# A change to a kernel

A Trainium2 kernel in Tile. Each change is traced through the code before it is run; then its result is given, and at the end why.

## The inputs

From the reference program:

~~~python
D_MODEL = 1024
BATCH = 1
SEQ = 512
DEPTH = 1
CHUNK = 64
QUERY_BLOCK = 128
HEAD_DIM = 64
SB_HEADS = 8
RW_HEADS = 8
BRANCH_WIDTH = 512
N_BRANCHES = 2
DECAY_LORA = 64
ICLR_LORA = 64
GATE_LORA = 160
D_FF = 2816
CONV_WIDTH = 3
NORM_EPS = 1e-6
GN_EPS = 64e-5
SB_COLS = 3 * BRANCH_WIDTH
RW_COLS = 3 * BRANCH_WIDTH + DECAY_LORA + ICLR_LORA + GATE_LORA
GATE_COLS = N_BRANCHES * D_MODEL
IN_COLS = SB_COLS + RW_COLS + GATE_COLS
kernel_name = "stickbreak_rwkv7_gated_hybrid"
_drawn_inputs = setup_inputs
def setup_inputs(seed: int = 0) -> dict:
    key = jax.random.key(seed)
    ks = jax.random.split(key, 26)
    L = DEPTH
    def nrm(k, shape, scale):
        return scale * jax.random.normal(k, shape, jnp.float32)
    def gain(k, shape):
        return 1.0 + 0.02 * jax.random.normal(k, shape, jnp.float32)
    return {
        "x": jax.random.normal(ks[0], (BATCH, SEQ, D_MODEL), jnp.float32),
        "attn_norm_g": gain(ks[1], (L, D_MODEL)),
        "w_in": nrm(ks[2], (L, D_MODEL, IN_COLS), D_MODEL ** -0.5),
        "q_norm_g": gain(ks[3], (L, HEAD_DIM)),
        "k_norm_g": gain(ks[4], (L, HEAD_DIM)),
        "rwkv_shift_mu": jax.random.uniform(ks[5], (L, RW_COLS), jnp.float32),
        "decay_base": jax.random.uniform(ks[6], (L, BRANCH_WIDTH), jnp.float32, minval=-6.0, maxval=1.0),
        "decay_up": nrm(ks[7], (L, DECAY_LORA, BRANCH_WIDTH), 0.5 * DECAY_LORA ** -0.5),
        "iclr_base": jax.random.uniform(ks[8], (L, BRANCH_WIDTH), jnp.float32, minval=-1.0, maxval=1.0),
        "iclr_up": nrm(ks[9], (L, ICLR_LORA, BRANCH_WIDTH), 0.5 * ICLR_LORA ** -0.5),
        "out_gate_up": nrm(ks[10], (L, GATE_LORA, BRANCH_WIDTH), GATE_LORA ** -0.5),
        "key_k": 0.85 + 0.02 * jax.random.normal(ks[11], (L, BRANCH_WIDTH), jnp.float32),
        "key_a": gain(ks[12], (L, BRANCH_WIDTH)),
        "bonus_rk": nrm(ks[13], (L, RW_HEADS, HEAD_DIM), 0.1),
        "group_norm_w": gain(ks[14], (L, BRANCH_WIDTH)),
        "group_norm_b": nrm(ks[15], (L, BRANCH_WIDTH), 0.02),
        "branch_gate_b": nrm(ks[16], (L, N_BRANCHES, D_MODEL), 0.02),
        "w_branch": nrm(ks[17], (L, N_BRANCHES, BRANCH_WIDTH, D_MODEL), BRANCH_WIDTH ** -0.5),
        "w_out": nrm(ks[18], (L, D_MODEL, D_MODEL), D_MODEL ** -0.5),
        "ffn_norm_g": gain(ks[19], (L, D_MODEL)),
        "w_ffn_up": nrm(ks[20], (L, D_MODEL, 2 * D_FF), D_MODEL ** -0.5),
        "ffn_conv_w": nrm(ks[21], (L, CONV_WIDTH, 2 * D_FF), CONV_WIDTH ** -0.5),
        "ffn_conv_b": nrm(ks[22], (L, 2 * D_FF), 0.02),
        "w_ffn_down": nrm(ks[23], (L, D_FF, D_MODEL), D_FF ** -0.5),
    }
def setup_inputs(seed=0):
    import zlib
    import numpy as np
    out = dict(_drawn_inputs(seed))
    spreads = {}
    factors = {'attn_norm_g': 3.549,
     'q_norm_g': 200.0,
     'k_norm_g': 200.0,
     'decay_up': 7.688,
     'key_k': 200.0,
     'key_a': 8.0,
     'group_norm_w': 185.15,
     'group_norm_b': 191.933,
     'branch_gate_b': 8.0,
     'ffn_norm_g': 21.847,
     'ffn_conv_b': 22.493}
    for name, (base, spread) in spreads.items():
        noise = np.random.default_rng([zlib.crc32(name.encode()), seed]).standard_normal(out[name].shape)
        drawn = base * np.exp(spread * noise) if base else spread * noise
        out[name] = __import__('jax').numpy.asarray(drawn.astype(out[name].dtype))
    for name, factor in factors.items():
        out[name] = (out[name] * factor).astype(out[name].dtype)
    return out
~~~

## The kernel

This version passes the check below. Parts that the changes do not touch are left out, as marked.

~~~python
import math
from contextlib import ExitStack
import concourse.bass as bass
import concourse.tile as tile
from concourse import mybir
from concourse._compat import with_exitstack
F32 = mybir.dt.float32
F32R = mybir.dt.float32r
BF16 = mybir.dt.bfloat16
AF = mybir.ActivationFunctionType
ALU = mybir.AluOpType
PSUM = bass.MemoryType.PSUM
DRAM = bass.MemoryType.DRAM
P = 128
D = 1024
T = 512
KT = D // P
BW = 512
DFF = 2816
NFF = DFF // P
SBC = 3 * BW
RWC = 3 * BW + 64 + 64 + 160
GOFF = SBC + RWC
CH = 64
NC = T // CH
GAM = math.exp(-0.5)
NORM_EPS = 1e-6
GN_EPS = 64e-5
NEG = -1.0e30
_SPEC = [("ag", 8), ("fg", 8), ("mu", 15), ("db", 4), ("ib", 4), ("keyk", 4), ("keya", 4), ("rk", 4),
         ("gw", 4), ("gb", 4), ("bg", 16), ("cw0", 44), ("cw1", 44), ("cw2", 44), ("cb", 44),
         ("qg", 1), ("kg", 1)]
VOFF = {}
_o = 0
for _n, _w in _SPEC:
    VOFF[_n] = _o
    _o += _w
NVEC = _o
_ORDER = mybir.DependencyInfo(mybir.DependencyClass.NoSync, mybir.DependencyReason.DATA)
SET_LE = "natural_log_exp_and_others"
SET_SG = "sigmoid_and_others"
SET_SI = "silu_and_others"
@with_exitstack
def hybrid_block(ctx: ExitStack, tc: tile.TileContext, xT, w_in, vecs, decay_up, iclr_up, out_gate_up,
                 w_branch, w_out, w_up, w_down, out):
    nc = tc.nc
    V, A, G, PE = nc.vector, nc.scalar, nc.gpsimd, nc.tensor
    class Rec:
        first = None
        def matmul(self, *a, **k):
            i = nc.tensor.matmul(*a, **k)
            self.first = self.first or i.ins.name
            return i
        def transpose(self, *a, **k):
            i = nc.tensor.transpose(*a, **k)
            self.first = self.first or i.ins.name
            return i
    PE = Rec()
    state = {"load": None, "members": [], "funcs": ()}
    def load_set(name, funcs):
        ld = A.preload_act_table_set(name)
        for m in state["members"]:
            tc.add_manual_dep(ld.ins, m.name, _ORDER, reason="table set order")
        state["load"], state["members"], state["funcs"] = ld, [], funcs
    def act(o, i, func, **kw):
        ins = A.activation(o, i, func, **kw)
        if func in (AF.Exp, AF.Ln, AF.Sigmoid, AF.Tanh, AF.Silu):
            assert func in state["funcs"], func
            tc.add_manual_dep(ins.ins, state["load"].ins.name, _ORDER, reason="table set order")
            state["members"].append(ins.ins)
        return ins
    pin = lambda i: i
    def f(ap):
        return ap.bitcast(F32)
    cpool = ctx.enter_context(tc.tile_pool(name="const", bufs=1))
    keep = ctx.enter_context(tc.tile_pool(name="keep", bufs=1))
    wpool = ctx.enter_context(tc.tile_pool(name="w", bufs=2))
    dram = ctx.enter_context(tc.tile_pool(name="dram", bufs=2, space=DRAM))
    gdram = ctx.enter_context(tc.tile_pool(name="gdram", bufs=1, space=DRAM))
    psd = ctx.enter_context(tc.tile_pool(name="psd", bufs=2, space=PSUM))
    vec = cpool.tile([P, NVEC], F32, name="vec")
    A.dma_start(vec, vecs)
    ident = cpool.tile([P, P], F32, name="ident")
    ones = cpool.tile([P, P], F32, name="ones")
    bor = cpool.tile([P, P], F32R, name="bor")
    cenr = cpool.tile([P, P], F32R, name="cenr")
    id2 = cpool.tile([P, CH], F32, name="id2")
    maskq = cpool.tile([P, P], F32, name="maskq")
    ntri = cpool.tile([P, P], F32R, name="ntri")
    none_ = cpool.tile([P, P], F32R, name="none")
    idb = cpool.tile([P, P], BF16, name="idb")
    mskb = cpool.tile([P, P], BF16, name="mskb")
    rst = cpool.tile([P, T], F32, name="rst")
    eps_n = cpool.tile([P, 1], F32, name="eps_n")
    eps_g = cpool.tile([P, 1], F32, name="eps_g")
    tmpc = keep.tile([P, P], F32, tag="rs2", name="tmpc")
    V.memset(ones, 1.0)
    V.memset(eps_n, NORM_EPS)
    V.memset(eps_g, GN_EPS)
    G.memset(ident, 0.0)
    G.affine_select(out=ident, in_=ident, compare_op=ALU.not_equal, fill=1.0, base=0,
                    pattern=[[-1, P]], channel_multiplier=1)
    bo = keep.tile([P, P], F32, tag="rs2", name="bo")
    V.memset(bo, 0.0)
    V.memset(bo[0:64, 0:64], 1.0)
    V.memset(bo[64:128, 64:128], 1.0)
    V.scalar_tensor_tensor(cenr, bo, -1.0 / 64.0, ident, op0=ALU.mult, op1=ALU.add)
    V.tensor_copy(bor, bo)
    V.tensor_copy(id2[0:64], ident[0:64, 0:64])
    V.tensor_copy(id2[64:128], ident[64:128, 64:128])
    V.memset(maskq, 1.0)
    for half in range(2):
        rows = slice(64 * half, 64 * half + 64)
        G.affine_select(out=maskq[rows, 0:64], in_=maskq[rows, 0:64], compare_op=ALU.is_ge, fill=0.0,
                        base=0, pattern=[[1, 64]], channel_multiplier=-1)
        G.affine_select(out=maskq[rows, 64:128], in_=maskq[rows, 64:128], compare_op=ALU.is_gt, fill=0.0,
                        base=0, pattern=[[1, 64]], channel_multiplier=-1)
    V.memset(tmpc, -1.0)
    V.tensor_copy(none_, tmpc)
    G.affine_select(out=tmpc, in_=tmpc, compare_op=ALU.is_ge, fill=0.0, base=0,
                    pattern=[[-1, P]], channel_multiplier=1)
    V.tensor_copy(ntri, tmpc)
    V.tensor_copy(idb, ident)
    mz = keep.tile([P, P], F32, tag="rs2", name="mz")
    V.memset(mz, 0.0)
    G.affine_select(out=mz, in_=mz, compare_op=ALU.is_gt, fill=NEG, base=0,
                    pattern=[[1, P]], channel_multiplier=-1)
    V.tensor_copy(mskb, mz)
    V.memset(rst, 1.0)
    V.memset(rst.rearrange("p (c t) -> p c t", t=CH)[:, :, CH - 1 : CH], 0.0)
    def vcol(n, i=0, w=1):
        return vec[:, VOFF[n] + i : VOFF[n] + i + w]
    mu1 = cpool.tile([P, 15], F32, name="mu1")
    V.tensor_scalar(mu1, vcol("mu", 0, 15), -1.0, 1.0, op0=ALU.mult, op1=ALU.add)
    ndb = cpool.tile([P, 8], F32, name="ndb")
    V.tensor_scalar(ndb, vcol("db", 0, 8), -1.0, None, op0=ALU.mult)
    ka1 = cpool.tile([P, 4], F32, name="ka1")
    V.tensor_scalar(ka1, vcol("keya", 0, 4), -1.0, 1.0, op0=ALU.mult, op1=ALU.add)
    qg8 = cpool.tile([P, 1], F32, name="qg8")
    V.tensor_scalar(qg8, vcol("qg"), 0.125, None, op0=ALU.mult)
    lup = cpool.tile([P, BW], F32, name="lup")
    ogu0 = cpool.tile([P, BW], F32, name="ogu0")
    TTG = cpool.tile([P, 16, 64], F32, name="TTG")
    TT = TTG[0:64]
    gl1 = TTG[96:128, 0:8].rearrange("p a b -> p (a b)")
    ogu1 = TTG[96:128, 8:16].rearrange("p a b -> p (a b)")
    A.dma_start(lup[0:64], decay_up)
    A.dma_start(lup[64:128], iclr_up)
    A.dma_start(ogu0, out_gate_up[0:128])
    A.dma_start(ogu1, out_gate_up[128:160])
    def load_w(src, nk):
        raw = wpool.tile([P, KT, P], F32, tag="wraw", name="wraw")
        nc.sync.dma_start(raw[:, 0:nk], src.rearrange("(k p) c -> p k c", p=P))
        hi = wpool.tile([P, KT, P], F32R, tag="whi", name="whi")
        lo = wpool.tile([P, KT, P], F32R, tag="wlo", name="wlo")
        A.copy(hi[:, 0:nk], raw[:, 0:nk])
        E = G if state.get("pool") else V
        E.tensor_tensor(lo[:, 0:nk], raw[:, 0:nk], f(hi[:, 0:nk]), op=ALU.subtract)
        return hi, lo
    def split(hi, lo, src):
        A.copy(hi, src)
        V.tensor_tensor(lo, src, f(hi), op=ALU.subtract)
    def mm3(ps, w, acts, first=True, last=True):
        hi, lo = w
        n = len(acts)
        for k, (ah, al) in enumerate(acts):
            PE.matmul(ps, hi[:, k, :], ah, start=(first and k == 0), stop=False)
            PE.matmul(ps, hi[:, k, :], al, start=False, stop=False)
            PE.matmul(ps, lo[:, k, :], ah, start=False, stop=(last and k == n - 1))
    def bank(pool=None, tag="pd"):
        return (pool or psd).tile([P, T], F32, tag=tag, name=tag)
    hhi = keep.tile([P, KT, T], F32R, tag="hhi", name="hhi")
    hlo = keep.tile([P, KT, T], F32R, tag="hlo", name="hlo")
    load_set(SET_LE, (AF.Exp, AF.Ln))
    def inv_rms_bcast(rs, tmp, tiles, pool):
        acc = pool.tile([P, T], F32, tag="ssa", name="ssa")
        for k, t_ in enumerate(tiles):
            if k == 0:
                act(acc, t_, AF.Square)
            else:
                sq = pool.tile([P, T], F32, tag="ssq", name="ssq", bufs=2)
                act(sq, t_, AF.Square)
                V.tensor_tensor(acc, acc, sq, op=ALU.add)
        ps = bank()
        PE.matmul(ps, ones, acc, start=True, stop=True)
        act(tmp, ps, AF.Ln, scale=1.0 / D, bias=eps_n)
        act(rs, tmp, AF.Exp, scale=-0.5)
    h_acts = [(hhi[:, k], hlo[:, k]) for k in range(KT)]
    def f32r_pair(pool, tag):
        if tag == "wt":
            return tuple(pool.tile([P, T], F32R, tag=tag, name=tag + x, bufs=2) for x in "hl")
        return tuple(pool.tile([P, T], F32R, tag=tag + x, name=tag + x) for x in "hl")
    def blk2(ps, mat, hi, lo):
        PE.matmul(ps, mat, hi, start=True, stop=False)
        PE.matmul(ps, mat, lo, start=False, stop=True)
    def sumsq(ps, src, sq, pool, tag, **kw):
        hi, lo = f32r_pair(pool, tag)
        act(hi, src, AF.Square, **kw)
        act(sq, src, AF.Square, **kw)
        V.tensor_tensor(lo, sq, f(hi), op=ALU.subtract)
        blk2(ps, bor, hi, lo)
    def shift_evac(dst, ps, mi, n=P):
        act(dst[0:n], ps[0:n], AF.Identity, scale=mu1[0:n, mi : mi + 1])
        V.scalar_tensor_tensor(dst[0:n, 1:T], ps[0:n, 0 : T - 1], vcol("mu", mi)[0:n], dst[0:n, 1:T],
                               op0=ALU.mult, op1=ALU.add)
    wal = keep.tile([P, T], F32, tag="rs2", name="wal")
    gl0 = cpool.tile([P, T], F32, name="gl0")
    RW0 = SBC
    LR0 = RW0 + 3 * BW
    with tc.tile_pool(name="p0", bufs=1) as p0, tc.tile_pool(name="ps0", bufs=1, space=PSUM) as ps0, \
            tc.manual_schedule(engines={mybir.EngineType.PE}):
        xt = p0.tile([P, KT, T], F32, name="xt")
        xv = xT.rearrange("(k p) t -> p k t", p=P)
        for k in range(0, KT, 2):
            nc.sync.dma_start(xt[:, k : k + 2], xv[:, k : k + 2])
            if k == 0:
                w0 = load_w(w_in[:, LR0 : LR0 + P], KT)
        w1 = load_w(w_in[:, LR0 + P : LR0 + 2 * P], KT)
        gw = p0.tile([P, KT, 32], F32, name="gw")
        nc.sync.dma_start(gw, w_in[:, LR0 + 2 * P : LR0 + 2 * P + 32].rearrange("(k p) c -> p k c", p=P))
        w2 = p0.tile([P, KT, 64], F32R, name="w2")
        xh = p0.tile([P, KT, T], F32R, name="xh")
        xl = p0.tile([P, KT, T], F32R, name="xl")
        rs = p0.tile([P, T], F32, name="rs")
        acc = p0.tile([P, T], F32, name="acc")
        pl0, pl1, pl2 = bank(), bank(), bank(ps0, "pl2")
        for k in range(KT):
            act(xh[:, k], xt[:, k], AF.Identity, scale=vcol("ag", k))
            V.scalar_tensor_tensor(xl[:, k], xt[:, k], vcol("ag", k), f(xh[:, k]), op0=ALU.mult, op1=ALU.subtract)
            if k == 0:
                act(acc, xt[:, k], AF.Square)
            else:
                sq = p0.tile([P, T], F32, tag="sq", name="sq", bufs=2)
                act(sq, xt[:, k], AF.Square)
                V.tensor_tensor(acc, acc, sq, op=ALU.add)
            mm3(pl0, (w0[0][:, k : k + 1], w0[1][:, k : k + 1]), [(xh[:, k], xl[:, k])], first=(k == 0),
                last=(k == KT - 1))
        A.copy(w2[:, :, 0:32], gw)
        V.tensor_tensor(w2[:, :, 32:64], gw, f(w2[:, :, 0:32]), op=ALU.subtract)
        for k in range(KT):
            mm3(pl1, (w1[0][:, k : k + 1], w1[1][:, k : k + 1]), [(xh[:, k], xl[:, k])], first=(k == 0),
                last=(k == KT - 1))
            if k == 1:
                pn = bank(ps0, "pn")
                PE.matmul(pn, ones, acc, start=True, stop=True)
        act(rs, pn, AF.Ln, scale=1.0 / D, bias=eps_n)
        act(rs, rs, AF.Exp, scale=-0.5)
        load_set(SET_SG, (AF.Sigmoid, AF.Tanh))
        for k in range(KT):
            PE.matmul(pl2[0:64], w2[:, k], xh[:, k], start=(k == 0), stop=False, skip_group_check=True)
            PE.matmul(pl2[0:32], w2[:, k, 0:32], xl[:, k], start=False, stop=(k == KT - 1), skip_group_check=True)
        def lr_evac(dst, ps, mi, n=P):
            y = p0.tile([P, T], F32, tag="y", name="y", bufs=2)
            V.tensor_tensor(y[0:n], ps[0:n], rs[0:n], op=ALU.mult)
            shift_evac(dst, y, mi, n)
        lr_evac(wal, pl0, 12)
        act(wal[0:64], wal[0:64], AF.Tanh)
        lr_evac(gl0, pl1, 13)
        act(gl0, gl0, AF.Sigmoid)
        for k in range(KT):
            hr = p0.tile([P, T], F32, tag="hr", name="hr", bufs=3)
            V.scalar_tensor_tensor(hr, xt[:, k], vcol("ag", k), rs, op0=ALU.mult, op1=ALU.mult)
            split(hhi[:, k], hlo[:, k], hr)
        y2 = p0.tile([32, T], F32, name="y2")
        A.copy(y2, pl2[32:64])
        V.tensor_tensor(y2, y2, pl2[0:32], op=ALU.add)
        lr_evac(gl1, y2, 14, 32)
        act(gl1, gl1, AF.Sigmoid)
    load_set(SET_LE, (AF.Exp, AF.Ln))
    o_sb = [keep.tile([P, T], F32, tag=f"o{i}", name=f"o{i}") for i in range(4)]
    o_rw = [keep.tile([P, T], F32, tag=f"o{i + 4}", name=f"o{i + 4}") for i in range(4)]
    ph1 = ExitStack()
    state["pool"] = True
    atp = ph1.enter_context(tc.tile_pool(name="at", bufs=1))
    rwp = ph1.enter_context(tc.tile_pool(name="rw", bufs=1))
    psr = ph1.enter_context(tc.tile_pool(name="psr", bufs=3, space=PSUM))
    psz = ph1.enter_context(tc.tile_pool(name="psz", bufs=2, space=PSUM))
    pso = ph1.enter_context(tc.tile_pool(name="pso", bufs=1, space=PSUM))
    G.memset(TT[32:64, :, 0:32], 0.0)
    def tmp(i):
        return rwp.tile([P, T], F32, tag=f"t{i}", name=f"t{i}")
    def c3(a):
        return a.rearrange("p (c t) -> p c t", t=CH)
    def rbank():
        return bank(psr, "pr")
    RD = [dict() for _ in range(4)]
    AD = [dict() for _ in range(4)]
    def evac_rw(p, which, ps):
        d = RD[p]
        if which == "k":
            d["k"] = tmp(0)
            shift_evac(d["k"], ps, 4 + p)
        elif which == "r":
            d["r"] = tmp(1)
            shift_evac(d["r"], ps, p)
        else:
            ARV = rwp.tile([P, NC, 3, CH], F32, tag="ARV", name="ARV", bufs=2)
            vv, pvc, mv = ARV[:, :, 2, :], c3(ps), vcol("mu", 8 + p)
            act(vv, pvc, AF.Identity, scale=mu1[:, 8 + p : 9 + p])
            V.scalar_tensor_tensor(vv[:, :, 1:CH], pvc[:, :, 0 : CH - 1], mv, vv[:, :, 1:CH],
                                   op0=ALU.mult, op1=ALU.add)
            V.scalar_tensor_tensor(vv[:, 1:NC, 0:1], pvc[:, 0 : NC - 1, CH - 1 : CH], mv, vv[:, 1:NC, 0:1],
                                   op0=ALU.mult, op1=ALU.add)
            d["ARV"] = ARV
    def evac_at(p, which, ps):
        if which == "v":
            t_ = atp.tile([P, T], F32, tag="e", name="vT", bufs=2)
        else:
            t_ = atp.tile([P, T], F32, tag="raw" + which, name="raw" + which)
        A.copy(t_, ps)
        AD[p][which] = t_
    def rw_stream(p):
        d = RD[p]
        yield ("after", f"prep{p - 1}")
        sic = []
        for j, bn in ((0, "db"), (1, "ib")):
            pl = rbank()
            PE.matmul(pl, lup[64 * j : 64 * j + 64, p * P : (p + 1) * P], wal[64 * j : 64 * j + 64, :],
                      start=True, stop=True)
            e = tmp(4 + j)
            act(e, pl, AF.Abs, bias=vcol(bn, p))
            act(e, e, AF.Exp, scale=-1.0)
            act(e, e, AF.Ln, bias=1.0)
            V.scalar_tensor_tensor(e, pl, ndb[:, 4 * j + p : 4 * j + p + 1], e, op0=ALU.min, op1=ALU.subtract)
            act(e, e, AF.Exp, bias=vcol(bn, p))
            sic.append(e)
            yield (854, 2000)
        s, ic = sic
        c = tmp(2)
        V.tensor_tensor_scan(c[:, ::-1], rst[:, ::-1], s[:, ::-1], 0.0, op0=ALU.mult, op1=ALU.add)
        fx = tmp(3)
        V.tensor_tensor(fx, c, s, op=ALU.subtract)
        GC = rwp.tile([P, NC, 1], F32, tag="GC", name="GC", bufs=2)
        act(GC, c3(c)[:, :, 0:1], AF.Exp, scale=-GAM)
        yield ("after", f"k{p}")
        k = d["k"]
        kk = s
        sh, sl = f32r_pair(rwp, "sl")
        act(sh, k, AF.Square, scale=vcol("keyk", p))
        act(kk, k, AF.Square, scale=vcol("keyk", p))
        V.tensor_tensor(sl, kk, f(sh), op=ALU.subtract)
        yield ("lat", LAT["sq"])
        pn = rbank()
        blk2(pn, bor, sh, sl)
        V.tensor_scalar(kk, pn, 1.0e-24, None, op0=ALU.max)
        act(kk, kk, AF.Ln)
        act(kk, kk, AF.Exp, scale=-0.5)
        V.scalar_tensor_tensor(kk, k, vcol("keyk", p), kk, op0=ALU.mult, op1=ALU.mult)
        yield (427, 0)
        yield ("after", f"r{p}")
        yield ("after", f"v{p}")
        r, ARV = d["r"], d["ARV"]
        BK = rwp.tile([P, NC, 2, CH], F32, tag="BK", name="BK", bufs=1)
        Rp, Ap, Vp = ARV[:, :, 0, :], ARV[:, :, 1, :], ARV[:, :, 2, :]
        act(Ap, c3(c), AF.Exp, scale=GAM)
        act(Rp, c3(fx), AF.Exp, scale=GAM)
        act(fx, fx, AF.Exp, scale=-GAM)
        e3 = c3(fx)
        V.scalar_tensor_tensor(Ap, c3(kk), -1.0, Ap, op0=ALU.mult, op1=ALU.mult)
        V.tensor_tensor(kk, kk, ic, op=ALU.mult)
        V.tensor_tensor(BK[:, :, 0, :], c3(kk), e3, op=ALU.mult)
        V.tensor_scalar(ic, ic, vcol("keya", p), ka1[:, p : p + 1], op0=ALU.mult, op1=ALU.add)
        V.tensor_tensor(k, k, ic, op=ALU.mult)
        V.tensor_tensor(BK[:, :, 1, :], c3(k), e3, op=ALU.mult)
        V.tensor_tensor(Rp, Rp, c3(r), op=ALU.mult)
        V.scalar_tensor_tensor(k, r, vcol("rk", p), k, op0=ALU.mult, op1=ALU.mult)
        rh, rl = f32r_pair(rwp, "sl")
        split(rh, rl, k)
        yield ("lat", LAT["prep"])
        pb = rbank()
        blk2(pb, bor, rh, rl)
        rkb = rwp.tile([P, T], F32, tag="rkb", name="rkb", bufs=2)
        V.tensor_tensor(c3(rkb), c3(pb), Vp, op=ALU.mult)
        yield (427, 0)
        yield ("set", f"prep{p}")
        sc = dram.tile([2, 16, 32, 32], F32, tag="sc", name="sc")
        QAs = []
        for hf in range(2):
            QA = rwp.tile([P, 4, 2, 256], F32, tag="QA", name="QA", bufs=4)
            QAs.append(QA)
            for c2 in range(2):
                pp = [rbank(), rbank()]
                for j in range(2):
                    ch = 4 * hf + 2 * c2 + j
                    PE.transpose(pp[j][:, 256:384], BK[:, ch].rearrange("p s t -> p (s t)"), ident)
                    PE.transpose(pp[j][:, 384:512], ARV[:, ch, 1:3].rearrange("p s t -> p (s t)"), ident)
                for h in range(2):
                    hr = slice(64 * h, 64 * h + 64)
                    for j in range(2):
                        ch = 4 * hf + 2 * c2 + j
                        PE.matmul(pp[h][:, j * P : (j + 1) * P], BK[hr, ch].rearrange("p s t -> p (s t)"),
                                  ARV[hr, ch, 0:2].rearrange("p s t -> p (s t)"), start=True, stop=True)
                for h in range(2):
                    V.tensor_tensor(QA[:, 2 * c2 : 2 * c2 + 2, h, 64:192],
                                    pp[h][:, 0:256].rearrange("p (j n) -> p j n", j=2),
                                    maskq[:, None, :].broadcast_to([P, 2, P]), op=ALU.mult)
                for j in range(2):
                    A.copy(QA[:, 2 * c2 + j].rearrange("p h (s n) -> p s h n", s=4)[:, 0:4:3],
                           pp[j][:, 256:512].rearrange("p (s h n) -> p s h n", s=2, h=2))
                yield (1280, LAT["st1"])
            for b in range(2):
                nc.sync.dma_start(
                    sc[b, hf * 8 : hf * 8 + 8].rearrange("q i t -> i q t"),
                    QA[32 * b : 32 * b + 32].rearrange("p c h n -> p (c h) n")[:, :, 128 + 32 * b : 160 + 32 * b])
        N = rwp.tile([32, 32, 32], F32, tag="N", name="N")
        nc.sync.dma_start(N, sc.rearrange("b q i t -> (b q) i t"))
        U = rwp.tile([32, 32, 32], F32, tag="U", name="U")
        tm = rwp.tile([32, 256], F32, tag="tm", name="tm")
        G.memset(U, 0.0)
        G.memset(U.rearrange("p i t -> p (i t)")[:, ::33], 1.0)
        for q in range(31):
            n = 31 - q
            tv = tm[:, : (q + 1) * n].rearrange("p (i t) -> p i t", i=q + 1)
            V.tensor_tensor(tv, U[:, 0 : q + 1, q : q + 1].broadcast_to([32, q + 1, n]),
                            N[:, q : q + 1, q + 1 :].broadcast_to([32, q + 1, n]), op=ALU.mult)
            V.tensor_tensor(U[:, 0 : q + 1, q + 1 :], U[:, 0 : q + 1, q + 1 :], tv, op=ALU.add)
        ut = rwp.tile([16, 32, 32], F32, tag="N", name="ut")
        V.tensor_copy(ut, U[0:16].rearrange("p i t -> p t i"))
        su = dram.tile([2, 16, 32, 32], F32, tag="su", name="su")
        st = dram.tile([16, 32, 32], F32, tag="st", name="st")
# ... lines 421 to 427 left out
        U1 = rwp.tile([64, 16, 32], F32, tag="U1", name="U1")
# ... lines 429 to 436 left out
        for hf in range(2):
            QA = QAs[hf]
# ... lines 439 to 451 left out
        for hf in range(2):
            QA = QAs[hf]
# ... lines 454 to 469 left out
            MY = rwp.tile([P, 4, P], F32, tag="MY", name="MY", bufs=2)
# ... lines 471 to 476 left out
        S = None
        for ch in range(NC):
            QA, MY, ci = QAs[ch // 4], MYs[ch // 4], ch % 4
            if ch < NC - 1:
# ... lines 481 to 487 left out
                Sn = rwp.tile([P, CH], F32, tag="S", name="S", bufs=2)
# ... lines 489 to 498 left out
            if ch < NC - 1:
                S = Sn
# ... lines 501 to 504 left out
        yn = rwp.tile([P, T], F32, tag="Yh", name="yn")
        V.tensor_scalar(yn, pd_, vcol("gw", p), None, op0=ALU.mult)
        rv = rwp.tile([P, T], F32, tag="Yl", name="rv")
# ... lines 508 to 510 left out
        V.tensor_tensor(sl, rv, f(sh), op=ALU.subtract)
# ... lines 512 to 514 left out
        act(rv, pv, AF.Ln, scale=1.0 / 64.0, bias=eps_g)
        act(rv, rv, AF.Exp, scale=-0.5)
        V.tensor_tensor(yn, yn, rv, op=ALU.mult)
# ... lines 518 to 522 left out
        V.tensor_tensor(o_rw[p], pg, yn, op=ALU.mult)
        yield (1708, 0)
    def att_stream(p):
        a = AD[p]
        for which, g in (("q", qg8), ("k", vcol("kg"))):
            yield ("after", f"a{which}{p}")
            raw = a[which]
            sq = atp.tile([P, T], F32, tag="e", name="sq", bufs=2)
# ... lines 531 to 546 left out
        vt = atp.tile([P, 4, P], F32, tag="vt", name="vt")
# ... lines 548 to 553 left out
        def scores(h, j):
# ... lines 555 to 559 left out
            e = atp.tile([P, T], F32, tag="e", name="e", bufs=2)
# ... lines 561 to 564 left out
            sph = atp.tile([P, n], F32R, tag=f"sph{j}", name=f"sph{j}")
            spl = atp.tile([P, n], F32R, tag=f"spl{j}", name=f"spl{j}")
# ... lines 567 to 569 left out
        def weights(h, j):
# ... lines 571 to 581 left out
            w = atp.tile([P, T], F32, tag="wt", name="wt", bufs=2)
# ... lines 583 to 585 left out
        def values(h, j):
            hr = slice(64 * h, 64 * h + 64)
            n = T - P * j
            PE.matmul(po[hr, j * P : T], vt[:, j, hr], st[h, j][3][:, 0:n], start=(j == 3), stop=(j == 0),
                      skip_group_check=True)
            return 4 * n * 0.42
        def lat(j):
            return LAT["att0"] + LAT["att1"] * (4 - j)
# ... lines 594 to 614 left out
    def evac_gate(c, b, ps):
        g = atp.tile([P, T], F32, tag="gs", name="gs", bufs=2)
        act(g, ps, AF.Identity, bias=vcol("bg", b * KT + c))
        gd = gdram.tile([P, T], F32, name=f"gd{c}_{b}")
        nc.sync.dma_start(gd, g)
        gates[c, b] = gd
# ... lines 621 to 629 left out
        def pick():
            for q in (rwq, atq):
                if q and ev.get(q[0][5], 1e12) <= clock["now"] + 4000:
                    return q.pop(0)
            if gq and (rwq or atq or len(gates) < NGATE):
                return gq.pop(0)
            for q in (rwq, atq):
                if q:
                    return q.pop(0)
# ... lines 639 to 655 left out
    NGATE = 16
    LOG = False
    R0, DN = 2500, 1
    LAT = dict(sq=2500, prep=9000, st1=600, solve=50000, state=700, att0=1500, att1=900, w=900, evac=2000)
# ... lines 660 to 662 left out
        live = [[g, 0.0, None] for g in streams]
# ... lines 664 to 708 left out
    def chain(*gens):
        for g in gens:
            yield from g
# ... lines 712 to 714 left out
    with tc.manual_schedule(engines={mybir.EngineType.PE}):
# ... lines 716 to 720 left out
    p2 = ph2.enter_context(tc.tile_pool(name="p2", bufs=1, reuse_waits="tile"))
    oh = p2.tile([P, 8, T], F32R, name="oh")
    ol = p2.tile([P, 8, T], F32R, name="ol")
    for i, t_ in enumerate(o_sb + o_rw):
        split(oh[:, i], ol[:, i], t_)
    mh = p2.tile([P, KT, T], F32R, name="mh")
    ml = p2.tile([P, KT, T], F32R, name="ml")
    for c in range(KT):
        terms = []
        for b in range(2):
            g = p2.tile([P, T], F32, tag="g", name="g", bufs=5)
# ... lines 732 to 744 left out
        V.tensor_tensor(terms[0], terms[0], terms[1], op=ALU.add)
# ... lines 746 to 748 left out
    x2 = [keep.tile([P, T], F32, tag=f"o{i}", name=f"x2_{i}") for i in range(KT)]
    h2h = keep.tile([P, KT, T], F32R, tag="hhi", name="h2h")
    h2l = keep.tile([P, KT, T], F32R, tag="hlo", name="h2l")
    for c in range(KT):
        xr = p2.tile([P, T], F32, tag="xr", name="xr", bufs=2)
        nc.sync.dma_start(xr, xT[c * P : (c + 1) * P])
        w = load_w(w_out[:, c * P : (c + 1) * P], KT)
        ps = bank()
        mm3(ps, w, m_acts)
        V.tensor_tensor(x2[c], ps, xr, op=ALU.add)
        xg = p2.tile([P, T], F32, tag="xg", name="xg", bufs=2)
        act(xg, x2[c], AF.Identity, scale=vcol("fg", c))
        split(h2h[:, c], h2l[:, c], xg)
    rs2 = keep.tile([P, T], F32, tag="rs2", name="rs2")
    tmp2 = p2.tile([P, T], F32, name="tmp2")
# ... lines 764 to 767 left out
    p3 = ctx.enter_context(tc.tile_pool(name="p3", bufs=2))
    dh = p3.tile([P, NFF, T], F32R, name="dh", bufs=1)
    dl = p3.tile([P, NFF, T], F32R, name="dl", bufs=1)
    for b in range(NFF):
        cv = []
        for j in range(2):
# ... lines 774 to 777 left out
            u = p3.tile([P, T], F32, tag="u", name="u")
            V.tensor_tensor(u, ps, rs2, op=ALU.mult)
            c_ = p3.tile([P, T], F32, tag=f"cv{j}", name=f"cv{j}")
# ... lines 781 to 787 left out
        V.tensor_tensor(cv[0], cv[0], cv[1], op=ALU.mult)
        split(dh[:, b], dl[:, b], cv[0])
    for c in range(KT):
        ps = bank()
        for k0 in range(0, NFF, KT):
# ... lines 793 to 795 left out
        V.tensor_tensor(x2[c], ps, x2[c], op=ALU.add)
        nc.sync.dma_start(out[c * P : (c + 1) * P], x2[c])
def _layout(inp):
    import numpy as np
    def col(a, n):
        return np.ascontiguousarray(np.asarray(a).reshape(n, P).T)
    mu = np.asarray(inp["rwkv_shift_mu"])[0]
# ... lines 803 to 805 left out
    cols = {"ag": col(g("attn_norm_g"), 8), "fg": col(g("ffn_norm_g"), 8), "mu": col(mu_p, 15),
# ... lines 807 to 810 left out
            "qg": np.tile(g("q_norm_g"), 2)[:, None], "kg": np.tile(g("k_norm_g"), 2)[:, None]}
    vecs = np.ascontiguousarray(np.concatenate([cols[n] for n, _ in _SPEC], axis=1))
# ... lines 813 to 815 left out
def kernel(**inputs):
# ... lines 817 to 821 left out
    for name, a in _layout(inputs).items():
        a = np.ascontiguousarray(a)
        arrays[f"in_{name}"] = a
        args[name] = nc.dram_tensor(f"in_{name}", a.shape, mybir.dt.from_np(a.dtype), kind="ExternalInput").ap()
    args["out"] = nc.dram_tensor("out_T", (D, T), F32, kind="ExternalOutput").ap()
# ... lines 827 to 831 left out
~~~

## The check

Each version is built for the chip and then run in the instruction-level simulator with its race detector on. The run must end, and the outputs must be finite and agree with the reference within bounds. A version can fail by a data race, a semaphore race, a deadlock, NaN or inf, wrong values, a read of memory that it has not written, or a refusal by the build. The simulator fills memory that was never written with NaN and refuses most reads of bytes that still belong to an earlier tile. Tile gives a tile its slot at its first write; tiles of one tag take their slots in the order in which the code first writes them, while other ready work may be reordered; a deadlock over slots is found when the kernel is built.

## Change 1, to the kernel above

~~~diff
--- before.py
+++ after.py
@@ -69,7 +69,7 @@
             tc.add_manual_dep(ins.ins, state["load"].ins.name, _ORDER, reason="table set order")
             state["members"].append(ins.ins)
         return ins
-    pin = lambda i: i
+    load_set(SET_LE, (AF.Exp, AF.Ln))
     def f(ap):
         return ap.bitcast(F32)
     cpool = ctx.enter_context(tc.tile_pool(name="const", bufs=1))
@@ -79,75 +79,12 @@
     gdram = ctx.enter_context(tc.tile_pool(name="gdram", bufs=1, space=DRAM))
     psd = ctx.enter_context(tc.tile_pool(name="psd", bufs=2, space=PSUM))
     vec = cpool.tile([P, NVEC], F32, name="vec")
-    A.dma_start(vec, vecs)
-    ident = cpool.tile([P, P], F32, name="ident")
     ones = cpool.tile([P, P], F32, name="ones")
-    bor = cpool.tile([P, P], F32R, name="bor")
-    cenr = cpool.tile([P, P], F32R, name="cenr")
-    id2 = cpool.tile([P, CH], F32, name="id2")
-    maskq = cpool.tile([P, P], F32, name="maskq")
-    ntri = cpool.tile([P, P], F32R, name="ntri")
-    none_ = cpool.tile([P, P], F32R, name="none")
-    idb = cpool.tile([P, P], BF16, name="idb")
-    mskb = cpool.tile([P, P], BF16, name="mskb")
-    rst = cpool.tile([P, T], F32, name="rst")
     eps_n = cpool.tile([P, 1], F32, name="eps_n")
-    eps_g = cpool.tile([P, 1], F32, name="eps_g")
-    tmpc = keep.tile([P, P], F32, tag="rs2", name="tmpc")
     V.memset(ones, 1.0)
     V.memset(eps_n, NORM_EPS)
-    V.memset(eps_g, GN_EPS)
-    G.memset(ident, 0.0)
-    G.affine_select(out=ident, in_=ident, compare_op=ALU.not_equal, fill=1.0, base=0,
-                    pattern=[[-1, P]], channel_multiplier=1)
-    bo = keep.tile([P, P], F32, tag="rs2", name="bo")
-    V.memset(bo, 0.0)
-    V.memset(bo[0:64, 0:64], 1.0)
-    V.memset(bo[64:128, 64:128], 1.0)
-    V.scalar_tensor_tensor(cenr, bo, -1.0 / 64.0, ident, op0=ALU.mult, op1=ALU.add)
-    V.tensor_copy(bor, bo)
-    V.tensor_copy(id2[0:64], ident[0:64, 0:64])
-    V.tensor_copy(id2[64:128], ident[64:128, 64:128])
-    V.memset(maskq, 1.0)
-    for half in range(2):
-        rows = slice(64 * half, 64 * half + 64)
-        G.affine_select(out=maskq[rows, 0:64], in_=maskq[rows, 0:64], compare_op=ALU.is_ge, fill=0.0,
-                        base=0, pattern=[[1, 64]], channel_multiplier=-1)
-        G.affine_select(out=maskq[rows, 64:128], in_=maskq[rows, 64:128], compare_op=ALU.is_gt, fill=0.0,
-                        base=0, pattern=[[1, 64]], channel_multiplier=-1)
-    V.memset(tmpc, -1.0)
-    V.tensor_copy(none_, tmpc)
-    G.affine_select(out=tmpc, in_=tmpc, compare_op=ALU.is_ge, fill=0.0, base=0,
-                    pattern=[[-1, P]], channel_multiplier=1)
-    V.tensor_copy(ntri, tmpc)
-    V.tensor_copy(idb, ident)
-    mz = keep.tile([P, P], F32, tag="rs2", name="mz")
-    V.memset(mz, 0.0)
-    G.affine_select(out=mz, in_=mz, compare_op=ALU.is_gt, fill=NEG, base=0,
-                    pattern=[[1, P]], channel_multiplier=-1)
-    V.tensor_copy(mskb, mz)
-    V.memset(rst, 1.0)
-    V.memset(rst.rearrange("p (c t) -> p c t", t=CH)[:, :, CH - 1 : CH], 0.0)
     def vcol(n, i=0, w=1):
         return vec[:, VOFF[n] + i : VOFF[n] + i + w]
-    mu1 = cpool.tile([P, 15], F32, name="mu1")
-    V.tensor_scalar(mu1, vcol("mu", 0, 15), -1.0, 1.0, op0=ALU.mult, op1=ALU.add)
-    ndb = cpool.tile([P, 8], F32, name="ndb")
-    V.tensor_scalar(ndb, vcol("db", 0, 8), -1.0, None, op0=ALU.mult)
-    ka1 = cpool.tile([P, 4], F32, name="ka1")
-    V.tensor_scalar(ka1, vcol("keya", 0, 4), -1.0, 1.0, op0=ALU.mult, op1=ALU.add)
-    qg8 = cpool.tile([P, 1], F32, name="qg8")
-    V.tensor_scalar(qg8, vcol("qg"), 0.125, None, op0=ALU.mult)
-    lup = cpool.tile([P, BW], F32, name="lup")
-    ogu0 = cpool.tile([P, BW], F32, name="ogu0")
-    TTG = cpool.tile([P, 16, 64], F32, name="TTG")
-    TT = TTG[0:64]
-    gl1 = TTG[96:128, 0:8].rearrange("p a b -> p (a b)")
-    ogu1 = TTG[96:128, 8:16].rearrange("p a b -> p (a b)")
-    A.dma_start(lup[0:64], decay_up)
-    A.dma_start(lup[64:128], iclr_up)
-    A.dma_start(ogu0, out_gate_up[0:128])
-    A.dma_start(ogu1, out_gate_up[128:160])
     def load_w(src, nk):
         raw = wpool.tile([P, KT, P], F32, tag="wraw", name="wraw")
         nc.sync.dma_start(raw[:, 0:nk], src.rearrange("(k p) c -> p k c", p=P))
@@ -171,7 +108,6 @@
         return (pool or psd).tile([P, T], F32, tag=tag, name=tag)
     hhi = keep.tile([P, KT, T], F32R, tag="hhi", name="hhi")
     hlo = keep.tile([P, KT, T], F32R, tag="hlo", name="hlo")
-    load_set(SET_LE, (AF.Exp, AF.Ln))
     def inv_rms_bcast(rs, tmp, tiles, pool):
         acc = pool.tile([P, T], F32, tag="ssa", name="ssa")
         for k, t_ in enumerate(tiles):
@@ -203,46 +139,78 @@
         act(dst[0:n], ps[0:n], AF.Identity, scale=mu1[0:n, mi : mi + 1])
         V.scalar_tensor_tensor(dst[0:n, 1:T], ps[0:n, 0 : T - 1], vcol("mu", mi)[0:n], dst[0:n, 1:T],
                                op0=ALU.mult, op1=ALU.add)
+    lup = cpool.tile([P, BW], F32, name="lup")
+    ogu0 = cpool.tile([P, BW], F32, name="ogu0")
+    TTG = cpool.tile([P, 16, 64], F32, name="TTG")
+    TT = TTG[0:64]
+    gl1 = TTG[96:128, 0:8].rearrange("p a b -> p (a b)")
+    ogu1 = TTG[96:128, 8:16].rearrange("p a b -> p (a b)")
     wal = keep.tile([P, T], F32, tag="rs2", name="wal")
     gl0 = cpool.tile([P, T], F32, name="gl0")
     RW0 = SBC
     LR0 = RW0 + 3 * BW
     with tc.tile_pool(name="p0", bufs=1) as p0, tc.tile_pool(name="ps0", bufs=1, space=PSUM) as ps0, \
-            tc.manual_schedule(engines={mybir.EngineType.PE}):
+            tc.manual_schedule(engines={mybir.EngineType.PE, mybir.EngineType.SP}):
         xt = p0.tile([P, KT, T], F32, name="xt")
         xv = xT.rearrange("(k p) t -> p k t", p=P)
-        for k in range(0, KT, 2):
+        def wtiles():
+            return (wpool.tile([P, KT, P], F32, tag="wraw", name="wraw"),
+                    wpool.tile([P, KT, P], F32R, tag="whi", name="whi"),
+                    wpool.tile([P, KT, P], F32R, tag="wlo", name="wlo"))
+        def wdma(w, c0, k0, k1):
+            nc.sync.dma_start(w[0][:, k0:k1], w_in[k0 * P : k1 * P, c0 : c0 + P].rearrange("(k p) c -> p k c", p=P))
+        w0, w1 = wtiles(), wtiles()
+        gw = p0.tile([P, KT, 32], F32, name="gw")
+        w2 = p0.tile([P, KT, 64], F32R, name="w2")
+        A.dma_start(vec, vecs)
+        nc.sync.dma_start(xt[:, 0:1], xv[:, 0:1])
+        wdma(w0, LR0, 0, 4)
+        nc.sync.dma_start(xt[:, 1:2], xv[:, 1:2])
+        wdma(w0, LR0, 4, 8)
+        for k in range(2, KT, 2):
             nc.sync.dma_start(xt[:, k : k + 2], xv[:, k : k + 2])
-            if k == 0:
-                w0 = load_w(w_in[:, LR0 : LR0 + P], KT)
-        w1 = load_w(w_in[:, LR0 + P : LR0 + 2 * P], KT)
-        gw = p0.tile([P, KT, 32], F32, name="gw")
+        wdma(w1, LR0 + P, 0, 8)
         nc.sync.dma_start(gw, w_in[:, LR0 + 2 * P : LR0 + 2 * P + 32].rearrange("(k p) c -> p k c", p=P))
-        w2 = p0.tile([P, KT, 64], F32R, name="w2")
+        nc.sync.dma_start(lup[0:64], decay_up)
+        nc.sync.dma_start(lup[64:128], iclr_up)
         xh = p0.tile([P, KT, T], F32R, name="xh")
         xl = p0.tile([P, KT, T], F32R, name="xl")
         rs = p0.tile([P, T], F32, name="rs")
         acc = p0.tile([P, T], F32, name="acc")
         pl0, pl1, pl2 = bank(), bank(), bank(ps0, "pl2")
         for k in range(KT):
+            if k % 4 == 0:
+                A.copy(w0[1][:, k : k + 4], w0[0][:, k : k + 4])
+                V.tensor_tensor(w0[2][:, k : k + 4], w0[0][:, k : k + 4], f(w0[1][:, k : k + 4]), op=ALU.subtract)
             act(xh[:, k], xt[:, k], AF.Identity, scale=vcol("ag", k))
             V.scalar_tensor_tensor(xl[:, k], xt[:, k], vcol("ag", k), f(xh[:, k]), op0=ALU.mult, op1=ALU.subtract)
-            if k == 0:
-                act(acc, xt[:, k], AF.Square)
+            sq = acc if k == 0 else p0.tile([P, T], F32, tag="sq", name="sq", bufs=2)
+            if k % 2 == 0:
+                G.tensor_tensor(sq, xt[:, k], xt[:, k], op=ALU.mult)
             else:
-                sq = p0.tile([P, T], F32, tag="sq", name="sq", bufs=2)
                 act(sq, xt[:, k], AF.Square)
+            if k > 0:
                 V.tensor_tensor(acc, acc, sq, op=ALU.add)
-            mm3(pl0, (w0[0][:, k : k + 1], w0[1][:, k : k + 1]), [(xh[:, k], xl[:, k])], first=(k == 0),
+            mm3(pl0, (w0[1][:, k : k + 1], w0[2][:, k : k + 1]), [(xh[:, k], xl[:, k])], first=(k == 0),
                 last=(k == KT - 1))
+        A.copy(w1[1], w1[0])
+        G.tensor_tensor(w1[2], w1[0], f(w1[1]), op=ALU.subtract)
         A.copy(w2[:, :, 0:32], gw)
-        V.tensor_tensor(w2[:, :, 32:64], gw, f(w2[:, :, 0:32]), op=ALU.subtract)
+        G.tensor_tensor(w2[:, :, 32:64], gw, f(w2[:, :, 0:32]), op=ALU.subtract)
+        pn = bank(ps0, "pn")
         for k in range(KT):
-            mm3(pl1, (w1[0][:, k : k + 1], w1[1][:, k : k + 1]), [(xh[:, k], xl[:, k])], first=(k == 0),
+            if k == 1:
+                PE.matmul(pn, ones, acc, start=True, stop=True)
+            mm3(pl1, (w1[1][:, k : k + 1], w1[2][:, k : k + 1]), [(xh[:, k], xl[:, k])], first=(k == 0),
                 last=(k == KT - 1))
-            if k == 1:
-                pn = bank(ps0, "pn")
-                PE.matmul(pn, ones, acc, start=True, stop=True)
+        mu1 = cpool.tile([P, 15], F32, name="mu1")
+        V.tensor_scalar(mu1, vcol("mu", 0, 15), -1.0, 1.0, op0=ALU.mult, op1=ALU.add)
+        ndb = cpool.tile([P, 8], F32, name="ndb")
+        V.tensor_scalar(ndb, vcol("db", 0, 8), -1.0, None, op0=ALU.mult)
+        ka1 = cpool.tile([P, 4], F32, name="ka1")
+        V.tensor_scalar(ka1, vcol("keya", 0, 4), -1.0, 1.0, op0=ALU.mult, op1=ALU.add)
+        qg8 = cpool.tile([P, 1], F32, name="qg8")
+        V.tensor_scalar(qg8, vcol("qg"), 0.125, None, op0=ALU.mult)
         act(rs, pn, AF.Ln, scale=1.0 / D, bias=eps_n)
         act(rs, rs, AF.Exp, scale=-0.5)
         load_set(SET_SG, (AF.Sigmoid, AF.Tanh))
@@ -266,6 +234,52 @@
         V.tensor_tensor(y2, y2, pl2[0:32], op=ALU.add)
         lr_evac(gl1, y2, 14, 32)
         act(gl1, gl1, AF.Sigmoid)
+        ident = cpool.tile([P, P], F32, name="ident")
+        bor = cpool.tile([P, P], F32R, name="bor")
+        cenr = cpool.tile([P, P], F32R, name="cenr")
+        id2 = cpool.tile([P, CH], F32, name="id2")
+        maskq = cpool.tile([P, P], F32, name="maskq")
+        ntri = cpool.tile([P, P], F32R, name="ntri")
+        none_ = cpool.tile([P, P], F32R, name="none")
+        idb = cpool.tile([P, P], BF16, name="idb")
+        mskb = cpool.tile([P, P], BF16, name="mskb")
+        rst = cpool.tile([P, T], F32, name="rst")
+        eps_g = cpool.tile([P, 1], F32, name="eps_g")
+        tmpc = p0.tile([P, P], F32, name="tmpc")
+        V.memset(eps_g, GN_EPS)
+        G.memset(ident, 0.0)
+        G.affine_select(out=ident, in_=ident, compare_op=ALU.not_equal, fill=1.0, base=0,
+                        pattern=[[-1, P]], channel_multiplier=1)
+        bo = p0.tile([P, P], F32, name="bo")
+        V.memset(bo, 0.0)
+        V.memset(bo[0:64, 0:64], 1.0)
+        V.memset(bo[64:128, 64:128], 1.0)
+        V.scalar_tensor_tensor(cenr, bo, -1.0 / 64.0, ident, op0=ALU.mult, op1=ALU.add)
+        V.tensor_copy(bor, bo)
+        V.tensor_copy(id2[0:64], ident[0:64, 0:64])
+        V.tensor_copy(id2[64:128], ident[64:128, 64:128])
+        V.memset(maskq, 1.0)
+        for half in range(2):
+            rows = slice(64 * half, 64 * half + 64)
+            G.affine_select(out=maskq[rows, 0:64], in_=maskq[rows, 0:64], compare_op=ALU.is_ge, fill=0.0,
+                            base=0, pattern=[[1, 64]], channel_multiplier=-1)
+            G.affine_select(out=maskq[rows, 64:128], in_=maskq[rows, 64:128], compare_op=ALU.is_gt, fill=0.0,
+                            base=0, pattern=[[1, 64]], channel_multiplier=-1)
+        V.memset(tmpc, -1.0)
+        V.tensor_copy(none_, tmpc)
+        G.affine_select(out=tmpc, in_=tmpc, compare_op=ALU.is_ge, fill=0.0, base=0,
+                        pattern=[[-1, P]], channel_multiplier=1)
+        V.tensor_copy(ntri, tmpc)
+        V.tensor_copy(idb, ident)
+        mz = p0.tile([P, P], F32, name="mz")
+        V.memset(mz, 0.0)
+        G.affine_select(out=mz, in_=mz, compare_op=ALU.is_gt, fill=NEG, base=0,
+                        pattern=[[1, P]], channel_multiplier=-1)
+        V.tensor_copy(mskb, mz)
+        V.memset(rst, 1.0)
+        V.memset(rst.rearrange("p (c t) -> p c t", t=CH)[:, :, CH - 1 : CH], 0.0)
+        nc.sync.dma_start(ogu0, out_gate_up[0:128])
+        nc.sync.dma_start(ogu1, out_gate_up[128:160])
     load_set(SET_LE, (AF.Exp, AF.Ln))
     o_sb = [keep.tile([P, T], F32, tag=f"o{i}", name=f"o{i}") for i in range(4)]
     o_rw = [keep.tile([P, T], F32, tag=f"o{i + 4}", name=f"o{i + 4}") for i in range(4)]
~~~

### Trace

1. The hunks in order.
 - `pin` is deleted, and `load_set(SET_LE, (AF.Exp, AF.Ln))` moves to just after `act`.
 - The early constant block goes. `vec`, `ones` and `eps_n` stay, while `ident`, `bor`, `cenr`, masks, `rst`, `mu1`, `ndb`, `ka1`, `qg8` and the LoRA loads leave.
 - The later `load_set(SET_LE...)` is removed.
 - `lup`, `ogu0`, `TTG` and its views are declared just before `wal`.
 - In `p0`, the manual schedule gains SP. `wtiles`/`wdma` replace two `load_w` calls, DMAs are cut and reordered, and `vec` is loaded here.
 - The k loop converts `w0` in halves, and even k squares go to `G`.
 - `w1` and `w2` residuals go to `G`. `pn` is declared earlier, with its matmul placed before the `pl1` product of k=1. `mu1`, `ndb`, `ka1` and `qg8` follow.
 - Constants are built at the end of `p0`; `tmpc`, `bo` and `mz` become `p0` tiles. `ogu0` and `ogu1` load there through SP.

2. The first hunk. Is a table-dependent activation left without a load? `act` reads `state["load"].ins.name` only for Exp, Ln, Sigmoid, Tanh and Silu. The first such call is `act(rs, pn, AF.Ln, ...)`, with `state["funcs"] == (Exp, Ln)` from the moved call. Then `load_set(SET_SG, ...)` adds a dependency on both members. Between the old and new places there is no activation of a listed function, so the sequence of sets is unchanged. `pin` has no printed use. It was an identity lambda, and a use in the left-out parts cannot be judged.

3. Removed constants: who reads them before their new writes? Within `p0`, up to the constant block, the readers are `ones` (matmul into `pn`), `eps_n` (Ln bias), `vec` (scales) and `mu1` (in `shift_evac`). `ones` and `eps_n` keep their early `V.memset`. `vec` is written by `A.dma_start(vec, vecs)` before the k loop traces `vcol("ag", k)`. `mu1` is written by `V.tensor_scalar(mu1, ...)` before `lr_evac(wal, pl0, 12)`. `shift_evac` is a closure over the enclosing function's local, so binding at call time suffices. `bor`, `ident`, `maskq`, `rst` and `eps_g` are first read in the streams or helpers called after `p0`. All are assigned in the same function, and a `with` block opens no scope.

4. Tag `rs2` of `keep`, bufs=1. Previously the first writes were `bo`, `tmpc`, `mz`, `wal`, later `rs2`. Now it holds only `wal` and later `rs2`. Could `wal` be displaced? `rs2` is written after all `rw_stream` readers in code order, so the order is kept. `tmpc`, `bo` and `mz` have three separate names in `p0`, so no slot is shared between them. Reads of them are `tensor_copy` or `affine_select` after the memset in trace order, tracked as ordinary dependencies.

5. Weight tags, two slots each. `w0, w1 = wtiles(), wtiles()` writes nothing. First writes: `wraw` by `wdma(w0, LR0, 0, 4)` then `wdma(w1, LR0 + P, 0, 8)`; `whi` by `A.copy(w0[1][:, 0:4], ...)` then `A.copy(w1[1], w1[0])`; `wlo` by `V.tensor_tensor(w0[2]...)` then `G.tensor_tensor(w1[2]...)`. Two tiles over two slots need no release. The next `load_w` takes `w0`'s `whi` and `wlo` slots after the `pl0` products. The SP order contains no DMA waiting on a later one, so no cycle arises.

6. Indices. `wdma(w0, LR0, 4, 8)` reads rows 512 to 1023 into k 4..7, and the first call rows 0 to 511 into k 0..3. At k=0 the conversion covers 0:4 and at k=4 it covers 4:8; k=7 reads 7 of the second half. `xt` arrives as 0:1, 1:2, then 2:4, 4:6, 6:8: all eight. `mm3` gets `(w0[1], w0[2])`, hi and lo, matching its `hi, lo = w`; element 0 is raw and is not passed. `pl1` likewise uses `w1[1], w1[2]`.

7. The squares. k=0: `sq = acc`, `G.tensor_tensor(sq, xt[:,0], xt[:,0], mult)` fills `acc`, and no add follows. k=1: ACT fills a `sq` slot and V adds. k=2: G fills the other. k=3: ACT reuses k=1's slot after its add. k=6 is G and k=7 is ACT. Could two engines racing for two slots break the order? First writes of a tag come in code order, and each slot frees on a V add that depends only on earlier squares, so the chain advances. Both inputs and the output are SBUF F32, which GpSimd may touch; the Trainium skill's PSUM page bars it only from PSUM. The sum is the same eight squares.

8. G residuals: `w1[2]` and `w2[:, :, 32:64]` read SBUF tiles and write F32R in SBUF, the same operand kinds as `load_w` uses with `E = G`. `w2` columns 0:32 come from `A.copy` and 32:64 from G, and both are read by `PE.matmul(pl2[0:64], w2[:, k], ...)` afterwards.

9. PE order: eight `pl0` triples, `pl1` k=0, then `pn`, then `pl1` k=1..7, then `pl2`. Is interleaving `pn` inside the open `pl1` group harmful? `pn` is a separate tile of `ps0`, hence its own bank, so its start flag clears other bits than `pl1`'s. `pn` waits on the last `acc` add, which needs no PE result after `pl0`. Banks: two `pd`, `pl2`, `pn`, four of eight.

10. `TTG`: `gl1` occupies rows 96:128, slices 0:8, and `ogu1` slices 8:16. The order of first writes flips, but it is one tile and the byte ranges are disjoint. `G.memset(TT[32:64, :, 0:32], 0.0)` follows outside. `lup` is filled by two SP DMAs (64 rows each) and `ogu0` by one; their readers in `rw_stream` come later in trace.

11. Space: `p0` grows by 3 × 512 = 1536 bytes. Its own total is about 71 KiB, beside `keep` near 50, `w` 24 and `const` about 20 KiB, which is well under 208 KiB. When `p0` closes, the later pools reuse its bytes after the last `mz`, `bo` and `tmpc` readers, which Tile tracks as releases.

12. Constant block details. `maskq` halves, `cenr` from `bo` and `ident`, `ntri` after `none_` from `tmpc` (the in-place select waits for that copy), and `mskb` keep their operands and values. `act(acc...)` by ACT for k=0 is gone, with the G product covering every byte.

13. Weighing: no step produced a fault. The riskiest new accesses are the `sq` slots shared by ACT and G, closed by `V.tensor_tensor(acc, acc, sq, op=ALU.add)` releasing each slot in order, and the late `mu1`, closed by its `V.tensor_scalar` preceding `lr_evac(wal, pl0, 12)`. What remains open is SP in the manual schedule, whose printed order has no backward wait. The forecast is that the version passes.

Verdict before the run: it passes the check (chance of passing: 88 in 100).

### Result

The version passed the check.

## Why change 1 passed

A near version deadlocked:

~~~text
DeadlockException: Deadlock detected!
Tile bo_313 (needed by I-314, InstMemset from kernel.py::254) is waiting for a slot of tag 'rs2' of pool 'keep' (bufs=1); all of that tag's slots are held by wal_82.
Tile U_1353 (needed by I-1355, InstMemset from kernel.py::423) is waiting for a slot of tag 'U' (without tag= or offset=, a tile's tag is its name) of pool 'rw' (bufs=1); all of that tag's slots are held by U_734.
Tile whi_513 (needed by I-515, InstTensorCopy from kernel.py::93) is waiting for a slot of tag 'whi' (without tag= or offset=, a tile's tag is its name) of pool 'w' (bufs=2); all of that tag's slots are held by whi_432, whi_478.
[cut]
~~~

From that version to this one:

~~~diff
--- before.py
+++ after.py
@@ -235,50 +235,50 @@
         lr_evac(gl1, y2, 14, 32)
         act(gl1, gl1, AF.Sigmoid)
-    ident = cpool.tile([P, P], F32, name="ident")
-    bor = cpool.tile([P, P], F32R, name="bor")
-    cenr = cpool.tile([P, P], F32R, name="cenr")
-    id2 = cpool.tile([P, CH], F32, name="id2")
-    maskq = cpool.tile([P, P], F32, name="maskq")
-    ntri = cpool.tile([P, P], F32R, name="ntri")
-    none_ = cpool.tile([P, P], F32R, name="none")
-    idb = cpool.tile([P, P], BF16, name="idb")
-    mskb = cpool.tile([P, P], BF16, name="mskb")
-    rst = cpool.tile([P, T], F32, name="rst")
-    eps_g = cpool.tile([P, 1], F32, name="eps_g")
-    tmpc = keep.tile([P, P], F32, tag="rs2", name="tmpc")
-    V.memset(eps_g, GN_EPS)
-    G.memset(ident, 0.0)
-    G.affine_select(out=ident, in_=ident, compare_op=ALU.not_equal, fill=1.0, base=0,
-                    pattern=[[-1, P]], channel_multiplier=1)
-    bo = keep.tile([P, P], F32, tag="rs2", name="bo")
-    V.memset(bo, 0.0)
-    V.memset(bo[0:64, 0:64], 1.0)
-    V.memset(bo[64:128, 64:128], 1.0)
-    V.scalar_tensor_tensor(cenr, bo, -1.0 / 64.0, ident, op0=ALU.mult, op1=ALU.add)
-    V.tensor_copy(bor, bo)
-    V.tensor_copy(id2[0:64], ident[0:64, 0:64])
-    V.tensor_copy(id2[64:128], ident[64:128, 64:128])
-    V.memset(maskq, 1.0)
-    for half in range(2):
-        rows = slice(64 * half, 64 * half + 64)
-        G.affine_select(out=maskq[rows, 0:64], in_=maskq[rows, 0:64], compare_op=ALU.is_ge, fill=0.0,
-                        base=0, pattern=[[1, 64]], channel_multiplier=-1)
-        G.affine_select(out=maskq[rows, 64:128], in_=maskq[rows, 64:128], compare_op=ALU.is_gt, fill=0.0,
-                        base=0, pattern=[[1, 64]], channel_multiplier=-1)
-    V.memset(tmpc, -1.0)
-    V.tensor_copy(none_, tmpc)
-    G.affine_select(out=tmpc, in_=tmpc, compare_op=ALU.is_ge, fill=0.0, base=0,
-                    pattern=[[-1, P]], channel_multiplier=1)
-    V.tensor_copy(ntri, tmpc)
-    V.tensor_copy(idb, ident)
-    mz = keep.tile([P, P], F32, tag="rs2", name="mz")
-    V.memset(mz, 0.0)
-    G.affine_select(out=mz, in_=mz, compare_op=ALU.is_gt, fill=NEG, base=0,
-                    pattern=[[1, P]], channel_multiplier=-1)
-    V.tensor_copy(mskb, mz)
-    V.memset(rst, 1.0)
-    V.memset(rst.rearrange("p (c t) -> p c t", t=CH)[:, :, CH - 1 : CH], 0.0)
-    nc.sync.dma_start(ogu0, out_gate_up[0:128])
-    nc.sync.dma_start(ogu1, out_gate_up[128:160])
+        ident = cpool.tile([P, P], F32, name="ident")
+        bor = cpool.tile([P, P], F32R, name="bor")
+        cenr = cpool.tile([P, P], F32R, name="cenr")
+        id2 = cpool.tile([P, CH], F32, name="id2")
+        maskq = cpool.tile([P, P], F32, name="maskq")
+        ntri = cpool.tile([P, P], F32R, name="ntri")
+        none_ = cpool.tile([P, P], F32R, name="none")
+        idb = cpool.tile([P, P], BF16, name="idb")
+        mskb = cpool.tile([P, P], BF16, name="mskb")
+        rst = cpool.tile([P, T], F32, name="rst")
+        eps_g = cpool.tile([P, 1], F32, name="eps_g")
+        tmpc = p0.tile([P, P], F32, name="tmpc")
+        V.memset(eps_g, GN_EPS)
+        G.memset(ident, 0.0)
+        G.affine_select(out=ident, in_=ident, compare_op=ALU.not_equal, fill=1.0, base=0,
+                        pattern=[[-1, P]], channel_multiplier=1)
+        bo = p0.tile([P, P], F32, name="bo")
+        V.memset(bo, 0.0)
+        V.memset(bo[0:64, 0:64], 1.0)
+        V.memset(bo[64:128, 64:128], 1.0)
+        V.scalar_tensor_tensor(cenr, bo, -1.0 / 64.0, ident, op0=ALU.mult, op1=ALU.add)
+        V.tensor_copy(bor, bo)
+        V.tensor_copy(id2[0:64], ident[0:64, 0:64])
+        V.tensor_copy(id2[64:128], ident[64:128, 64:128])
+        V.memset(maskq, 1.0)
+        for half in range(2):
+            rows = slice(64 * half, 64 * half + 64)
+            G.affine_select(out=maskq[rows, 0:64], in_=maskq[rows, 0:64], compare_op=ALU.is_ge, fill=0.0,
+                            base=0, pattern=[[1, 64]], channel_multiplier=-1)
+            G.affine_select(out=maskq[rows, 64:128], in_=maskq[rows, 64:128], compare_op=ALU.is_gt, fill=0.0,
+                            base=0, pattern=[[1, 64]], channel_multiplier=-1)
+        V.memset(tmpc, -1.0)
+        V.tensor_copy(none_, tmpc)
+        G.affine_select(out=tmpc, in_=tmpc, compare_op=ALU.is_ge, fill=0.0, base=0,
+                        pattern=[[-1, P]], channel_multiplier=1)
+        V.tensor_copy(ntri, tmpc)
+        V.tensor_copy(idb, ident)
+        mz = p0.tile([P, P], F32, name="mz")
+        V.memset(mz, 0.0)
+        G.affine_select(out=mz, in_=mz, compare_op=ALU.is_gt, fill=NEG, base=0,
+                        pattern=[[1, P]], channel_multiplier=-1)
+        V.tensor_copy(mskb, mz)
+        V.memset(rst, 1.0)
+        V.memset(rst.rearrange("p (c t) -> p c t", t=CH)[:, :, CH - 1 : CH], 0.0)
+        nc.sync.dma_start(ogu0, out_gate_up[0:128])
+        nc.sync.dma_start(ogu1, out_gate_up[128:160])
     load_set(SET_LE, (AF.Exp, AF.Ln))
     o_sb = [keep.tile([P, T], F32, tag=f"o{i}", name=f"o{i}") for i in range(4)]
~~~

The place most easily broken was the constants' scratch. Moving the block to the end of `p0` puts it after `wal`, which holds the single `rs2` slot of `keep` and is read by the `PE.matmul(pl, lup..., wal...)` lines of every `rw_stream`.

The near version kept `bo = keep.tile([P, P], F32, tag="rs2", name="bo")`, and likewise `tmpc` and `mz`. Its message names the result: `bo_313` waits for a slot of `rs2`, held by `wal_82`. The slot frees only after the last stream's `wal` matmul. Each stream after the first starts with `yield ("after", f"prep{p - 1}")`, so in the manual PE order its `wal` matmuls stand behind the previous stream's `blk2(pn, bor, sh, sl)`, which needs `bor`, and `V.tensor_copy(bor, bo)` needs `bo`. So the wait closes on itself. The `U_1353` and `whi_513` entries are likely work stuck behind it; the message does not link them.

The passing line is `bo = p0.tile([P, P], F32, name="bo")`, with `tmpc` and `mz` alike. Without a tag each has its own name as tag, as the message says, so `rs2` is left to `wal` and the late `rs2`. `p0.tile` also needs the block inside the `with`, hence the new indentation.

The original kernel used `rs2` for the scratch safely because all three were written and read before `wal`. The deciding rule, that a first write waits for a free slot of its tag, comes from the message.

On a chip. No chip run of this version is shown, and a pass in the simulator leaves that open.

The trace in hindsight. Step 4 decided it: "Now it holds only `wal` and later `rs2`", with the three scratch tiles on separate names. It asked only whether `wal` could be displaced; the danger was scratch waiting for `wal`.

Step 13's "The riskiest new accesses are the `sq` slots shared by ACT and G" and "the late `mu1`" leaves out the constants' scratch: the run beside it shows that scratch kept on the `rs2` slot deadlocks.

Step 4's "Reads of them are `tensor_copy` or `affine_select`" omits `V.scalar_tensor_tensor(cenr, bo, ...)`, which reads `bo`. Step 3's "first read in the streams or helpers called after `p0`" is false of `ident` and `maskq`, which the constant block itself reads. In both cases the read follows the write, so neither slip changes the verdict.

Step 11's "`const` about 20 KiB" recounts to about 17.4 KiB. The other figures hold: `p0` 71 KiB before the 1536 bytes, `keep` 50, `w` 24, about 164 KiB in all.

Steps 2 (`pin`) and 4 (first write of the late `rs2`) rested partly on left-out lines. The pass settles these and the doubt about SP in the manual schedule for this build.

To carry over. When a setup block is moved later, check for each scratch tile on a shared tag with one buffer whether a longer-lived tile of that tag is now written before it, and whether that tile's last reader needs the scratch's result or stands, in a manual order, behind work that needs it.
